# A change to a kernel

A Trainium2 kernel in raw Bass. Each change is traced through the code before it is run; then its result is given, and at the end why.

## The inputs

From the reference program:

~~~python
D_MODEL = 1024
BATCH = 1
SEQ = 256
DEPTH = 1
DEC_BATCH = 8
DEC_SEQ = 4
PAST_LEN = 2048
PAGE_SIZE = 128
POOL_WINDOWS = (2, 4, 8, 16)
POOL_GROUPS = len(POOL_WINDOWS)
POOL_GROUP_DIM = 128
POOL_DIM = POOL_GROUPS * POOL_GROUP_DIM
POOL_BUF = max(POOL_WINDOWS) - 1
N_HEADS = 8
HEAD_DK = 128
HEAD_DV = 128
QK_DIM = N_HEADS * HEAD_DK
V_DIM = N_HEADS * HEAD_DV
CONV_WIDTH = 4
CONV_DIM = 2 * QK_DIM + V_DIM
DELTA_CHUNK = 64
N_GROUPS = 4
EXPERTS_PER_GROUP = 8
N_EXPERTS = N_GROUPS * EXPERTS_PER_GROUP
TOP_K = 2
D_EXPERT = 256
IN_DIM = POOL_DIM + CONV_DIM + 2 * N_HEADS + V_DIM + 2 * D_MODEL
SPLITS = [int(s) for s in np.cumsum([POOL_DIM, CONV_DIM, N_HEADS, N_HEADS, V_DIM, D_MODEL])]
EPS = 1e-6
kernel_name = 'hybrid_pool_gdn_hmoe_step'
_drawn_inputs = setup_inputs
def setup_inputs(seed: int = 0) -> dict:
    key = jax.random.key(seed)
    ks = jax.random.split(key, 28)
    f32 = jnp.float32
    L = DEPTH
    def nrm(k, shape, scale):
        return jax.random.normal(k, shape, f32) * scale
    dt = jax.random.uniform(ks[11], (L, N_HEADS), f32, 0.001, 0.1)
    return {
        'x_prompt': nrm(ks[0], (BATCH, SEQ, D_MODEL), 1.0),
        'x_sample': nrm(ks[1], (DEC_BATCH, DEC_SEQ, D_MODEL), 1.0),
        'cache_pool': nrm(ks[2], (L, DEC_BATCH, POOL_BUF, POOL_DIM), 1.0),
        'cache_conv': nrm(ks[3], (L, DEC_BATCH, CONV_WIDTH - 1, CONV_DIM), 1.0),
        'state_delta': nrm(ks[4], (L, DEC_BATCH, N_HEADS, HEAD_DK, HEAD_DV), 0.3),
        'norm1_w': 1.0 + nrm(ks[5], (L, D_MODEL), 0.02),
        'w_in': nrm(ks[6], (L, D_MODEL, IN_DIM), D_MODEL ** -0.5),
        'w_pool': nrm(ks[7], (L, POOL_GROUPS, POOL_GROUP_DIM, POOL_GROUP_DIM), POOL_GROUP_DIM ** -0.5),
        'pool_scale': 1.0 + nrm(ks[8], (L, POOL_DIM), 0.1),
        'w_conv': nrm(ks[9], (L, CONV_WIDTH, CONV_DIM), CONV_WIDTH ** -0.5),
        'a_log': jnp.log(jax.random.uniform(ks[10], (L, N_HEADS), f32, 1.0, 16.0)),
        'dt_bias': jnp.log(jnp.expm1(dt)),
        'o_norm_w': 1.0 + nrm(ks[12], (L, HEAD_DV), 0.02),
        'w_branch_pool': nrm(ks[13], (L, POOL_DIM, D_MODEL), POOL_DIM ** -0.5),
        'w_branch_delta': nrm(ks[14], (L, V_DIM, D_MODEL), V_DIM ** -0.5),
        'w_out': nrm(ks[15], (L, D_MODEL, D_MODEL), D_MODEL ** -0.5),
        'norm2_w': 1.0 + nrm(ks[16], (L, D_MODEL), 0.02),
        'w_router_group': nrm(ks[17], (L, D_MODEL, N_GROUPS), D_MODEL ** -0.5),
        'b_router_group': nrm(ks[18], (L, N_GROUPS), 0.01),
        'w_router_expert': nrm(ks[19], (L, D_MODEL, N_GROUPS, EXPERTS_PER_GROUP), D_MODEL ** -0.5),
        'b_router_expert': nrm(ks[20], (L, N_GROUPS, EXPERTS_PER_GROUP), 0.01),
        'w_gate': nrm(ks[21], (L, N_EXPERTS, D_MODEL, D_EXPERT), D_MODEL ** -0.5),
        'w_up': nrm(ks[22], (L, N_EXPERTS, D_MODEL, D_EXPERT), D_MODEL ** -0.5),
        'w_down': nrm(ks[23], (L, N_EXPERTS, D_EXPERT, D_MODEL), D_EXPERT ** -0.5),
        'final_norm_w': 1.0 + nrm(ks[24], (D_MODEL,), 0.02),
    }
def setup_inputs(seed=0):
    import zlib
    import numpy as np
    out = dict(_drawn_inputs(seed))
    spreads = {}
    factors = {'b_router_expert': 5.374, 'final_norm_w': 2.856}
    for name, (base, spread) in spreads.items():
        noise = np.random.default_rng([zlib.crc32(name.encode()), seed]).standard_normal(out[name].shape)
        drawn = base * np.exp(spread * noise) if base else spread * noise
        out[name] = __import__('jax').numpy.asarray(drawn.astype(out[name].dtype))
    for name, factor in factors.items():
        out[name] = (out[name] * factor).astype(out[name].dtype)
    return out
~~~

## The kernel

This version passes the check below. Parts that the changes do not touch are left out, as marked.

~~~python
from contextlib import ExitStack
import concourse.bass as bass
from concourse import mybir
F32 = mybir.dt.float32
I32 = mybir.dt.int32
U32 = mybir.dt.uint32
ALU = mybir.AluOpType
ACT = mybir.ActivationFunctionType
AX = mybir.AxisListType
P = 128
D = 1024
KD = D // P
TP = 256
BD, TD = 8, 4
TS = BD * TD
T = TP + TS
TILES = [P, P, TS]
NT = len(TILES)
H = 8
DK = 128
NG = 4
PBUF = 15
CW = 4
NQKV = 3 * H
POOL_C, QKV_C = 0, NG * P
AB_C = QKV_C + NQKV * P
Z_C = AB_C + 2 * H
GATE_C = Z_C + H * P
NE, NGR, EPG = 32, 4, 8
FE = 256
QE = 4
CAP = P // QE
# ... lines 33 to 39 stand in the diff
EPS = 1e-6
SLOT = 8 * 256
RA = 6
PROJ = ([QKV_C + P * c for c in range(NQKV)] + [POOL_C + P * g for g in range(NG)]
        + [Z_C + P * h for h in range(H)] + [GATE_C + P * m for m in range(2 * KD)])
N_V, N_POOL, N_Z, N_GATE, N_PROJ = 2 * H, NQKV, NQKV + NG, NQKV + NG + H, len(PROJ)
IN_ITEMS = N_PROJ // 2
BP_ITEMS, BD_ITEMS, WO_ITEMS = 2, 4, 4
A_ITEMS = IN_ITEMS + BP_ITEMS + BD_ITEMS + WO_ITEMS
QKV_FAST, Z_FAST = range(1, NQKV // 2), range(N_Z // 2, N_GATE // 2)
FAST = (*QKV_FAST, *Z_FAST)
SQUARES_AT = (2, 4, 7, 8)
HT, HK = T // 2, KD // 2
P1, P6, P5, P7, P2, P3, P4 = range(1, 8)
SUM2, SUM4, SUM7, SUM5, SUM6 = range(1, 6)
SLOT_OF = [i % 4 if i < Z_FAST.stop else (2, 3, 0, 1, 4, 5)[i % RA] if i < Z_FAST.stop + RA else i % RA for i in range(A_ITEMS)]
def loads_in(s, upto=A_ITEMS):
    return sum(1 for i in range(upto) if SLOT_OF[i] == s)
def sums_slot(i):
# ... lines 59 to 76 left out
TILE, HALF = 32, P // 2
# ... lines 78 to 99 left out
ORDER = (2, 0, 1)
LOGIT_BANK, RANK_BANK = {2: 6, 0: 7, 1: 6}, {2: 6, 0: 7, 1: 7}
PIECES = [(0, 0), (1, 0), (0, 1), (1, 1), (2, None)]
NY = len(PIECES)
LAST_PIECES = [(t, c) for half in range(2) for c in (2 * half, 2 * half + 1) for t in range(2)] + [(2, None)]
LAST_BACK = (0, 1, 4, 7)
PEEL = 2
FIRST_TURNS, TURN = 1 + NT + 2 * NT, 2 * NT + 1 + NT
def hybrid_step(nc, x_prompt, x_sample, cache_pool, cache_conv, state_delta, norm1_w, w_in, w_pool,
# ... lines 109 to 124 left out
    with ExitStack() as ctx:
# ... lines 126 to 130 left out
        arena = sb("arena", [P, ARENA])
# ... lines 132 to 141 left out
        X = low.take(2 * H * P)
# ... lines 143 to 151 left out
        St = X[:, 2 * 4 * P:2 * H * P].rearrange("p (h v) -> p h v", h=H)
# ... lines 153 to 170 left out
        at = T * 9 + 4 * 32
# ... lines 172 to 197 left out
        ident, ones, triU = [arena[:, kept_at + P * i:kept_at + P * i + P] for i in range(3)]
# ... lines 199 to 214 left out
        zb = X.rearrange("p (g r n) -> p g r n", g=SET, r=2)
# ... lines 216 to 220 left out
        Xc, Yt = by_tile(X[:, 0:2 * H * TILE], TILE), by_tile(X[:, 6 * H * TILE:8 * H * TILE], TILE)
        half = by_tile(X[:, 2 * H * TILE:6 * H * TILE], HALF)
# ... lines 223 to 226 left out
        sc = sb("sc", [P, 768])
        scat = [0]
        def scal(*dims):
# ... lines 230 to 232 left out
            v = sc[:, scat[0]:scat[0] + n]
            scat[0] += n
            assert scat[0] <= 768
            if len(dims) == 2:
                v = v.rearrange("p (a b) -> p a b", a=dims[0])
            return v
        ss1, rs1 = scal(NT), scal(NT)
        ab = scal(NT, 2 * H)
        beta, g_ = scal(NT, H), scal(NT, H)
        t1, t2, t3, t4 = scal(NT, H), scal(NT, H), scal(NT, H), scal(NT, H)
        Gc, Gl = scal(NT, H), scal(NT, H)
        rqk = scal(NT, 2 * H)
        rq, rk = rqk[:, :, 0:H], rqk[:, :, H:2 * H]
        brk, nber, kds, eGl = scal(NT, H), scal(NT, H), scal(NT, H), scal(NT, H)
        nGc = scal(NT, H)
        eGd = scal(H, BD)
        NQ = 7
        qsrc, q4 = scal(NQ * H).rearrange("p (n h) -> p n h", n=NQ), scal(NQ * 2).rearrange("p (n j) -> p n j", n=NQ)
        Gc4, rk4, rq4, beta4, nber4, kds4, qs4 = [q4[:, i, :] for i in range(NQ)]
        oss, orr = scal(NT, H), scal(NT, H)
        gbd = scal(H, BD)
        sb_small = sb("sb_small", [P, 64])
        dtb, alog = sb_small[:, 8:8 + H], sb_small[:, 16:16 + H]
        bmask, invc = sb_small[:, 24:24 + BD], sb_small[:, 32:48]
        U4 = sb("U4", [TS, TS])
        B4 = sb("B4", [TS, TS])
        S4 = sb("S4", [TS, TS])
        qk_at = base_b + KD * T
        b = Cut(qk_at)
        x2 = b.take(2 * D).rearrange("p (n d) -> p n d", n=2)
        x2s = b.take(D // 4)
        slots.append(b.take(SLOT))
        n2_room = b.take(SLOT)
        n2b, n2bs = n2_room[:, 0:D], n2_room[:, D:D + D // 4]
        assert b.at <= qk_at + NQKV * T
        slots.extend(b.take(SLOT) for _ in range(3))
        G = b.take(NT * P).rearrange("p (n s) -> p n s", n=NT)
        back = b.take(T)
        assert b.at <= work0 and len(slots) == N_SLOTS
        x2p = b.take(2 * D).rearrange("p (n k q) -> p n k q", n=2, k=KD)
        x2d = b.take(D // 4).rearrange("p (k q) -> p k q", k=KD)
# ... lines 274 to 279 stand in the diff
        slots.append(b.take(SLOT))
        slots.append(n2_room)
        slots.append(arena[:, base_b:base_b + SLOT])
        slots.append(b.take(SLOT))
        assert b.at <= kept_at, (b.at, kept_at)
        sg = arena[:, base_b + SLOT:base_b + SLOT + FE]
        assert base_b + SLOT + FE <= qk_at
        act_ = h2T.rearrange("p k t -> p (k t)")[:, SLOT:SLOT + FE]
        fnb, fnbs = slots[SPARES[1]][:, 0:D], slots[SPARES[1]][:, D:D + D // 4]
        fn_row = slots[SPARES[2]][0:1, 0:D]
        wr_room = sb("wr", [P, KD * RW])
        wr = wr_room[:, :].rearrange("p (k n) -> p k n", k=KD)
        rb_ = sb("rb_", [P, RW])
        late_room = sb("late_room", [P, NT * 264 + 3 * P])
        r = late_room[:, 0:NT * 264].rearrange("p (t n) -> p t n", t=NT)
        mi = sb("mi", [P, NT, 16], U32)
        e0 = sb("e0", [P, NE])
        over = sb("over", [P, ROUNDS])
        more_i = sb("more_i", [P, 1], I32)
        strU, column_no, same_tok = [late_room[:, NT * 264 + P * i:NT * 264 + P * i + P] for i in range(3)]
        Gw = [late_room[:, P * i:P * i + P] for i in (4, 5)] + [wr_room[:, 0:P]]
        second = [wr_room[:, P:2 * P], strU, triU]
        dn_home = (late_room[:, 0:D // 2], sc[:, 256:256 + D // 2])
        def dn(at, n):
            half = at * 2 // D
            return dn_home[half][:, at - D // 2 * half:at - D // 2 * half + n]
        kept = sb("kept", [P, 3 * 2 * NT])
        w12, cf, cc = [kept[:, 2 * NT * i:2 * NT * i + 2 * NT].rearrange("p (t k) -> p t k", t=NT) for i in range(3)]
        place = sb("place", [P, 1])
        homes = [Sd[:, 0], Sd[:, 1], rows_d, rbd_room, late_room[:, 0:BD * P]] + [stage[:, BD * P * i:BD * P * i + BD * P] for i in range(3)]
        state = [v if i < 2 else (v.rearrange("p r h i -> p (r h i)") if i == 2 else v).rearrange("p (b v) -> p b v", b=BD)
                 for i, v in enumerate(homes)]
        rcat = [0]
        def rcut(*dims):
            n = 1
            for d in dims:
                n *= d
            v = r[:, :, rcat[0]:rcat[0] + n]
            rcat[0] += n
            assert rcat[0] <= r.shape[2]
            return v.rearrange("p t (a b) -> p t a b", a=dims[0]) if len(dims) == 2 else v
        lg, mxg, mxe, pen = rcut(RW), rcut(8), rcut(8), rcut(NGR)
# ... lines 322 to 328 stand in the diff
        tail_mid = sb_small[:, 5:7]
        def last_place(t, c):
            return x2s if t == 2 else x2[:, t, 256 * c:256 * c + 256]
        class Sems(dict):
            def __missing__(self, n):
                self[n] = sem(n)
                return self[n]
        S = Sems()
        ring_in = [sem(f"ring_in{i}") for i in range(N_SLOTS + 1)] + [S["x_in1"], S["x_in2"], sem("ring_in_base"), S["sd_out"]]
        def item_read(i):
            if i < IN_ITEMS:
                return S["proj"], product(i, P4) if i in FAST else chunk(2 * i + 1)
            i -= IN_ITEMS
            if i < BP_ITEMS:
                return S["bp_pe"], 4 * (i + 1)
            i -= BP_ITEMS
            if i < BD_ITEMS:
                return S["bd_pe"], delta_product(i, P4)
            return S["wo_pe"], len(WO_STEPS)
# ... lines 348 to 354 left out
        def added(i, k):
            return NT + len((SUM2, SUM4, SUM7, SUM5, SUM6)) * FAST.index(i) + k
        def weights_summed(i, k):
            return 1 + 4 * FAST.index(i) + k
# ... lines 359 to 393 left out
        def _(sp):
# ... lines 395 to 399 left out
            def diagonal_blocks():
# ... lines 401 to 413 left out
                sp.dma_start(X[:, 0:2 * H * TILE], x_image).then_inc(S["diag"], 16)
# ... lines 415 to 449 left out
            for i in range(A_ITEMS):
# ... lines 451 to 480 left out
                if i == RA + 13:
                    sp.wait_ge(S["memsets"], 1)
                    sp.dma_start(x_image, X[:, 0:2 * H * TILE]).then_inc(S["diag"], 16)
# ... lines 484 to 493 left out
                if i in STORE_AT:
                    store_states(STORE_AT.index(i))
# ... lines 496 to 527 left out
            part_load(1, w_up, QE + 1, SPARES[1])
            sp.wait_ge(S["bd_dve"], KD + 1)
            part_load(1, w_down, QE, EARLY_DOWN)
            for e, s in enumerate(ODD_GATES):
                sp.wait_ge(S["wo_pe"], WO_STEPS.index((1, WO_SLOTS.index(s))) + 1)
                part_load(1, w_gate, QE + e, s)
            part_load(1, w_up, QE + 3, SPARES[3])
            sp.wait_ge(S["xp_pool"], len(WO_STEPS))
            part_load(1, w_up, QE + 2, SPARES[2])
            sp.wait_ge(S["lgt"], NT)
            part_load(1, w_up, QE, SPARES[0])
            def pair_loads(i, ahead):
                first, then = (i % (QUADS // 2)) * (2 * QE), (ahead % (QUADS // 2)) * (2 * QE)
                gates(2 * i + 2, then, 0)
                if isinstance(i, int) and i == 0:
                    downs(1, first + QE)
                    ups(2, then)
                    gates(3, then + QE, 1)
                else:
                    ups(2 * i + 1, first + QE)
                    downs(2 * i + 1, first + QE)
                    gates(2 * i + 3, then + QE, 1)
# ... lines 550 to 556 left out
            last = ((end - 1) % (QUADS // 2)) * (2 * QE) + QE
# ... lines 558 to 573 left out
        def _(pool):
            chain = [0]
            def link(ins):
                chain[0] += 1
                ins.then_inc(S["pool_chain"], 1)
                pool.wait_ge(S["pool_chain"], chain[0])
            def fill(view, parts, pattern, base, mult, op, keep=1.0, other=0.0):
                link(nc.gpsimd.memset(view, keep))
                link(nc.gpsimd.affine_select(out=view, in_=view, compare_op=op, fill=other, base=base,
                                             pattern=pattern, channel_multiplier=mult))
            link(nc.gpsimd.memset(ident, 1.0))
            link(nc.gpsimd.memset(ones, 1.0))
            nc.gpsimd.affine_select(out=ident, in_=ident, compare_op=ALU.is_equal, fill=0.0, base=0,
                                    pattern=[[1, P]], channel_multiplier=-1).then_inc(S["masks"], 1)
            fill(triU, P, [[1, P]], 0, -1, ALU.is_ge)
            fill(above, P, [[1, P]], 0, -1, ALU.is_ge, 0.0, NEVER)
            for u in (U4, B4, S4):
                link(nc.gpsimd.memset(u[:, :], 1.0))
                v = u[:, :].rearrange("p (b t) -> p b t", t=TD)
                link(nc.gpsimd.affine_select(out=v, in_=v, compare_op=ALU.is_ge, fill=0.0, base=0,
                                             pattern=[[-TD, BD], [0, TD]], channel_multiplier=1))
                link(nc.gpsimd.affine_select(out=v, in_=v, compare_op=ALU.is_ge, fill=0.0, base=TD - 1,
                                             pattern=[[TD, BD], [0, TD]], channel_multiplier=-1))
            for u, b0 in ((U4, 0), (S4, -1)):
                link(nc.gpsimd.affine_select(out=u[:, :], in_=u[:, :], compare_op=ALU.is_ge, fill=0.0, base=b0,
                                             pattern=[[1, TS]], channel_multiplier=-1))
            link(nc.gpsimd.memset(lower, 1.0))
            link(nc.gpsimd.memset(lower[:, TILE // 2:TILE], 0.0))
            for q in range(7, 0, -1):
                v = lower[:, 0:TILE // 2]
                link(nc.gpsimd.affine_select(out=v, in_=v, compare_op=ALU.is_ge, fill=float(q % 2 == 0), base=-16 * q,
                                             pattern=[[0, TILE // 2]], channel_multiplier=1))
            link(nc.gpsimd.memset(bmask, 1.0))
            link(nc.gpsimd.affine_select(out=bmask, in_=bmask, compare_op=ALU.is_ge, fill=0.0, base=0,
                                         pattern=[[-TD, BD]], channel_multiplier=1))
            link(nc.gpsimd.affine_select(out=bmask, in_=bmask, compare_op=ALU.is_ge, fill=0.0, base=TD - 1,
                                         pattern=[[TD, BD]], channel_multiplier=-1))
            link(nc.gpsimd.memset(one_of_32, 0.0))
            link(nc.gpsimd.affine_select(out=one_of_32, in_=one_of_32, compare_op=ALU.not_equal, fill=1.0, base=0,
                                         pattern=[[1, 4], [-1, 32]], channel_multiplier=0))
            link(nc.gpsimd.memset(eye4, 0.0))
            for q in range(P // TS):
                link(nc.gpsimd.affine_select(out=eye4, in_=eye4, compare_op=ALU.not_equal, fill=1.0, base=-TS * q,
                                             pattern=[[-1, TS]], channel_multiplier=1))
            link(nc.gpsimd.iota(invc, pattern=[[1, 16]], base=1, channel_multiplier=0,
                                allow_small_or_imprecise_dtypes=True))
            link(nc.gpsimd.iota(e0[:, :], pattern=[[1, NE]], base=0, channel_multiplier=0,
                                allow_small_or_imprecise_dtypes=True))
            link(nc.gpsimd.iota(over[:, :], pattern=[[CAP, ROUNDS]], base=0, channel_multiplier=0,
                                allow_small_or_imprecise_dtypes=True))
            nc.gpsimd.iota(place[:, :], pattern=[[1, 1]], base=0, channel_multiplier=1,
                           allow_small_or_imprecise_dtypes=True).then_inc(S["masks"], 1)
# ... lines 626 to 633 left out
            def sum_weights(i):
# ... lines 635 to 638 left out
                before = [j for j in FAST if j < i and sums_slot(j) == sums_slot(i)]
                if before:
                    pool.wait_ge(S["proj"], product(before[-1], P4))
# ... lines 642 to 685 left out
            nc.gpsimd.memset(X, 0.0).then_inc(S["memsets"], 1)
# ... lines 687 to 690 left out
            nc.gpsimd.affine_select(out=xd, in_=xd, compare_op=ALU.not_equal, fill=1.0, base=0,
                                    pattern=[[1, 16], [-1, 16]], channel_multiplier=0).then_inc(S["memsets"], 1)
# ... lines 693 to 720 left out
            nc.gpsimd.memset(X[:, 2 * H * TILE:6 * H * TILE], 0.0).then_inc(S["memsets"], 1)
            pool.wait_ge(S["sub_done"], 1)
            for h in range(H):
                nc.gpsimd.tensor_tensor(state[h], state[h], eGd[:, h, :].unsqueeze(2).to_broadcast([P, BD, P]),
                                        ALU.mult).then_inc(S["sd_mul"], 1)
            def sum_delta_weights(j):
                item = IN_ITEMS + BP_ITEMS + j
                w = slots[SLOT_OF[item]].rearrange("p (k n) -> p k n", k=KD)
                a11, a12, a21, a22 = w[:, 0:HK, 0:P], w[:, HK:KD, 0:P], w[:, 0:HK, P:2 * P], w[:, HK:KD, P:2 * P]
                s1, s2, s3, s4 = [delta_sums(j)[:, i] for i in range(4)]
                pool.wait_ge(ring_in[SLOT_OF[item]], 16 * loads_in(SLOT_OF[item], item + 1))
                if j >= 2:
                    pool.wait_ge(S["bd_pe"], delta_product(j - 2, P4))
                nc.gpsimd.tensor_tensor(s1, a21, a22, ALU.add).then_inc(S["cols"], 1)
                pool.wait_ge(S["cols"], delta_summed(j, 1))
                nc.gpsimd.tensor_tensor(s2, s1, a11, ALU.subtract).then_inc(S["cols"], 1)
                nc.gpsimd.tensor_tensor(s3, a11, a21, ALU.subtract).then_inc(S["cols"], 1)
                pool.wait_ge(S["cols"], delta_summed(j, 2))
                nc.gpsimd.tensor_tensor(s4, a12, s2, ALU.subtract).then_inc(S["cols"], 1)
            pool.wait_ge(S["y_pe"], 3)
            pool.wait_ge(S["merge"], N_MERGE)
            sum_delta_weights(0)
# ... lines 743 to 748 stand in the diff
                link(nc.gpsimd.affine_select(out=same_tok[:, :], in_=same_tok[:, :], compare_op=ALU.not_equal, fill=1.0,
                                             base=shift, pattern=[[-1, P]], channel_multiplier=1))
            pool.wait_ge(S["misc_in"], 16 * 5)
            link(nc.gpsimd.memset(wr[:, :, NGR:8], 0.0))
            nc.gpsimd.memset(rb_[:, NGR:8], LOW).then_inc(S["cols"], 1)
            for j in range(1, BD_ITEMS):
                sum_delta_weights(j)
            pool.wait_ge(S["y_done"], N_Y)
            pool.wait_ge(S["nb_in"], 16 * 5)
            for n, (t, j) in enumerate(WO_STEPS):
                pool.wait_ge(S["wo_dve"], n + 1)
                if t == 2:
                    nc.gpsimd.tensor_tensor(x2d, x2s.rearrange("p (q k) -> p k q", k=KD), n2bs.rearrange("p (q k) -> p k q", k=KD),
                                            ALU.mult).then_inc(S["xp_pool"], 1)
                else:
                    cols = slice(256 * j, 256 * j + 256)
                    nc.gpsimd.tensor_tensor(x2p[:, t, :, TS * j:TS * j + TS], x2[:, t, cols].rearrange("p (q k) -> p k q", k=KD),
                                            n2b[:, cols].rearrange("p (q k) -> p k q", k=KD), ALU.mult).then_inc(S["xp_pool"], 1)
# ... lines 767 to 772 left out
        def _(act):
            chain = [0]
            def link(ins):
                chain[0] += 1
                ins.then_inc(S["act_chain"], 1)
                act.wait_ge(S["act_chain"], chain[0])
# ... lines 779 to 788 left out
            def x_root(t):
                act.wait_ge(S["sums"], ORDER.index(t) + 1)
# ... lines 791 to 1019 left out
            def step_square(n):
# ... lines 1021 to 1023 left out
                nc.scalar.activation(xgT_room[:, 256 * (n % 4):256 * (n % 4) + 256], src, ACT.Square,
# ... lines 1025 to 1034 left out
            def root(t):
                act.wait_ge(S["z_dve"], 2 * ORDER.index(t) + 1)
                nc.scalar.activation(rs1[:, t:t + 1], rs1[:, t:t + 1], ACT.Sqrt).then_inc(S["z_root"], 1)
            def scale_rows(t):
                act.wait_ge(S["z_dve"], 2 * ORDER.index(t) + 2)
# ... lines 1040 to 1135 left out
            before = end * (2 * NY) - NY
            def square(to, src, room, added):
                act.wait_ge(S["m_yadd"], before + added)
# ... lines 1139 to 1146 left out
            for t in range(2):
                square(lead[:, t:t + 1], x2[:, t, 0:512], xgT_room[:, 512 * t:512 * t + 512], 3 + t)
            act.wait_ge(S["m_dn1"], end * 2 + 1)
            nc.scalar.activation(dn(768, 256), ps[3][:, 0:256], ACT.Copy).then_inc(S["m_dnA"], 1)
            for j in range(4, 8):
                t, c = LAST_PIECES[j]
                act.wait_ge(S["wo_sq"], len(WO_STEPS) + 2)
                square((tail_mid if c == 2 else tail_sq)[:, t:t + 1], last_place(t, c),
                       xgT_room[:, 256 * (j - 4):256 * (j - 4) + 256], j + 1)
# ... lines 1156 to 1167 left out
        def _(pe):
# ... lines 1169 to 1172 left out
            def warm(n):
                for _ in range(n):
                    last = mm(ps[5][:, T:T + P], ones, ident, start=True, stop=True)
# ... lines 1176 to 1181 left out
            def scale_rows_out(t):
                m = TILES[t]
                pe.wait_ge(S["xn"], ORDER.index(t) + 2)
                mm(ps[t][:, T:T + m], ones[0:m, :], rs_diag[0:m, t, 0:m], start=True, stop=True).then_inc(S["x_t"], 1)
# ... lines 1186 to 1210 left out
            def block_product(to, left, right, first=True):
                for k in range(HK):
                    last = mm(to[:, 0:HT], left[:, k, :], right[:, k, :], start=(first and k == 0), stop=(k == HK - 1),
                              skip_group_check=True)
# ... lines 1215 to 1289 left out
            def decay_sums():
                bank = ps[7][:, T:T + 192]
                pe.wait_ge(S["g_done"], 1)
                for t in range(2):
                    mm(bank[:, 64 + 8 * t:72 + 8 * t], triU, g_[:, t], start=False, stop=True, skip_group_check=True)
                    mm(bank[:, 96 + 8 * t:104 + 8 * t], ones, g_[:, t], start=False, stop=True, skip_group_check=True)
                mm(bank[0:TS, 80:88], U4[:, :], g_[0:TS, 2], start=False, stop=True, skip_group_check=True)
                mm(bank[0:TS, 112:120], B4[:, :], g_[0:TS, 2], start=False, stop=True, skip_group_check=True)
                mm(bank[:, 128:192], ones[0:TS, :], gbd[0:TS].rearrange("p h b -> p (h b)"),
                   start=False, stop=True, skip_group_check=True).then_inc(S["pe_G"], 1)
            def nothing():
                pass
            for i in QKV_FAST:
# ... lines 1303 to 1310 left out
                if i in SQUARES_AT:
                    squares(SQUARES_AT.index(i))
# ... lines 1313 to 1360 left out
            def sample_rows():
                pe.wait_ge(S["decrb"], 3)
                pe.wait_ge(S["wp_ev"], NG)
                for g, own in enumerate(QUAD):
                    mm(ps[7][own, 0:6 * TS], ones[0:TS, 0:TS], rbd[:, g].rearrange("p r j i -> p (r j i)"), start=True, stop=True)
# ... lines 1366 to 1583 left out
            early, late = range(NG // 2), range(NG // 2, NG)
# ... lines 1585 to 1589 left out
            branch_pool(0, late)
# ... lines 1591 to 1595 left out
            branch_pool(1, late)
# ... lines 1597 to 1611 left out
            branch_pool(4, late)
# ... lines 1613 to 1618 left out
            def delta_block(bank, left, right, first=True):
                for k in range(HK):
                    last = mm(bank[:, 0:HT], left[:, k, :], right[:, k, :], start=(first and k == 0), stop=(k == HK - 1),
                              skip_group_check=True)
# ... lines 1623 to 1653 left out
            def wo_half(n, ks):
                t, j = WO_STEPS[n]
                bank = ps[4 + n % 2]
                for k in ks:
                    if n == 0:
                        pe.wait_ge(S["bd_dve"], k + 1)
                    if t == 2:
                        for q in range(WO_ITEMS):
                            w = slots[SLOT_OF[A_ITEMS - WO_ITEMS + q]].rearrange("p (k n) -> p k n", k=KD)
                            last = mm(bank[TS * q:TS * q + TS, 0:256], merged[:, k, TP:T], w[:, k, :],
                                      start=(k == 0), stop=(k == KD - 1))
                    else:
                        w = slots[SLOT_OF[A_ITEMS - WO_ITEMS + j]].rearrange("p (k n) -> p k n", k=KD)
                        last = mm(bank[:, 0:256], merged[:, k, P * t:P * t + P], w[:, k, :],
# ... lines 1668 to 1677 left out
                last.then_inc(S["h2_t"], 1)
            def step_logits(n):
                t, j = WO_STEPS[n]
                if n <= LAST_STEP - 1:
                    pe.wait_ge(S["h2_ev"], n + 1)
                else:
                    pe.wait_ge(S["h2_last"], 1)
                if n == 0:
                    pe.wait_ge(S["bd_dve"], KD + 1)
                chunks = range(KD) if t == 2 else (2 * j, 2 * j + 1)
                for k in chunks:
                    for own in ([slice(TS * g, TS * g + TS) for g in range(4)] if t == 2 else [slice(0, P)]):
                        last = mm(ps[LOGIT_BANK[t]][own, 0:RW], h2T[:, k, P * t:P * t + TILES[t]], wr[:, k, :],
                                  start=(k == 0), stop=(k == KD - 1))
                if chunks[-1] == KD - 1:
                    last.then_inc(S["lgt"], 1)
            def step_rank(t, earlier, own):
                bank = ps[RANK_BANK[t]]
                before = ORDER[:ORDER.index(t)]
# ... lines 1697 to 1709 stand in the diff
                    to = ps[k // 4][:, P * (k % 4):P * (k % 4) + P]
                    if t == 2:
                        for g in range(4):
                            own = slice(TS * g, TS * g + TS)
                            ins = mm(to[own, :], x2d[own, k, :], G[own, 2, :],
                                     start=(first and k % 4 == 0), stop=(last_tile and k % 4 == 3), skip_group_check=True)
                    else:
                        ins = mm(to, x2p[:, t, k, :], G[:, t, :],
                                 start=(first and k % 4 == 0), stop=(last_tile and k % 4 == 3), skip_group_check=True)
                    if last_tile and k % 4 == 3:
                        ins.then_inc(S[f"m_g{k // 4}"], 1)
            def sample_squares(n):
                if n == 1:
                    pe.wait_ge(S["wo_sq"], 1)
                else:
                    pe.wait_ge(S["wo_sq"], len(WO_STEPS) + len(LAST_PIECES) - 2)
                mm(ps[7][:, 0:1], same_tok[:, :], oss[:, 2, 0:1] if n == 1 else tail_sq[:, 2:3],
                   start=True, stop=True).then_inc(S["ssq_pe"], 1)
            for n in range(len(WO_STEPS)):
# ... lines 1729 to 1742 left out
                if n == 6:
                    pe.wait_ge(S["seating"], 2)
# ... lines 1745 to 1751 left out
            pe.wait_ge(S["seating"], 4)
# ... lines 1753 to 1764 left out
            def rank_totals():
                for s in ORDER:
                    m = TILES[s]
                    last = mm(ps[6][:, 0:NE], ones[0:m, :], picks[0:m, s, :], start=(s == ORDER[0]), stop=(s == ORDER[-1]))
# ... lines 1769 to 1772 left out
            def loaded(table, i, u):
                n = i + 1 if table in (EVEN_GATES, ODD_GATES) else 2 * i + u + 1
                for s in table:
                    base = loads_in(s) if s < RA else 0
# ... lines 1777 to 1782 left out
                    if (s in UPS or s == DOWNS[0]) and not (isinstance(n, int) and n == 1):
                        base -= 1
                    pe.wait_ge(ring_in[s], (n + base) * 16)
            def products(i, u, table, to):
                w = [slots[s].rearrange("p (k n) -> p k n", k=KD) for s in table]
                for k in range(KD):
                    if table in (EVEN_GATES, ODD_GATES) and k == 4:
                        pe.wait_ge(S["m_xg1"], 2 * i + u + 1)
                    for e in range(QE):
                        last = mm(to[CAP * e:CAP * e + CAP, 0:FE], xgT[:, k, CAP * e:CAP * e + CAP], w[e][:, k, :],
# ... lines 1793 to 1816 left out
            def final_weights():
                pe.wait_ge(S["nb_in"], 16 * 6)
                pe.wait_ge(S["m_sg"], 2 * PEEL)
                for c in range(2):
                    for at in (0, 256):
                        last = mm(ps[c][:, at:at + 256], ones[0:1, :], fn_row[:, 512 * c + at:512 * c + at + 256],
                                  start=True, stop=True)
                    last.then_inc(S["lgt"], 1)
                for g in range(4):
                    last = mm(ps[2][TS * g:TS * g + TS, FE:2 * FE], ones[0:1, 0:TS], fn_row[:, 256 * g:256 * g + 256],
# ... lines 1827 to 1834 left out
            def down_half(u, table, half):
                for c in range(2):
                    for e in range(QE):
                        w = slots[table[e]].rearrange("p (c n) -> p c n", c=2)
                        last = mm(ps[5 + half][CAP * e:CAP * e + CAP, :], actT[:, c, CAP * e:CAP * e + CAP],
                                  w[:, c, 512 * half:512 * half + 512], start=(c == 0), stop=(c == 1))
                last.then_inc(S[f"m_dn{half}"], 1)
            def way_back(q, u, pieces):
                for j in pieces:
                    t, half = PIECES[j]
                    bank = ps[4 if (NY * u + j) % 2 else 7]
# ... lines 1846 to 1851 left out
                    if t == 2:
                        for g in range(4):
                            last = mm(bank[TS * g:TS * g + TS, 0:256], back[:, TP:T], dn(256 * g, 256),
                                      start=True, stop=True)
                    else:
                        last = mm(bank[:, :], back[:, P * t:P * t + P], dn(512 * half, 512),
                                  start=True, stop=True)
                    last.then_inc(S["m_y"], 1)
            def last_down(half, part, c):
                bank = ps[((5, 2), (6, 3))[half][part]]
                at = 512 * half + 256 * part
                for e in range(QE):
                    w = slots[LAST_DOWNS[e]].rearrange("p (c n) -> p c n", c=2)
                    last = mm(bank[CAP * e:CAP * e + CAP, 0:256], actT[:, c, CAP * e:CAP * e + CAP],
                              w[:, c, at:at + 256], start=(c == 0), stop=(c == 1))
                return last
            def last_back(q, pieces):
                for j in pieces:
                    t, c = LAST_PIECES[j]
                    bank = ps[LAST_BACK[j % 4]]
                    if j >= 4:
                        pe.wait_ge(S["m_yadd"], (q + 1) * NY + (j - 3))
                    if t == 2:
                        for g in range(4):
                            last = mm(bank[TS * g:TS * g + TS, 0:256], back[:, TP:T], dn(256 * g, 256),
                                      start=True, stop=True)
                    else:
                        last = mm(bank[:, 0:256], back[:, P * t:P * t + P], dn(256 * c, 256),
# ... lines 1880 to 1910 left out
            def last_pair(i):
# ... lines 1912 to 1931 left out
                pe.wait_ge(S["last_in0"], 16 * QE)
# ... lines 1933 to 1937 left out
                pe.wait_ge(S["last_in1"], 16 * QE)
# ... lines 1939 to 1945 left out
                pe.wait_ge(S["ab_in"], 16 * (3 + QE))
# ... lines 1947 to 1964 left out
        def _(dve):
            V = nc.vector
            chain = [0]
            def link(ins):
                chain[0] += 1
                ins.then_inc(S["dve_chain"], 1)
                dve.wait_ge(S["dve_chain"], chain[0])
            def last_as(ins, s, v):
                ins.then_inc(S[s], 1)
                dve.wait_ge(S[s], v)
            def spread(v, m, n):
                return v.unsqueeze(2).to_broadcast([m, v.shape[1], n])
            last_as(V.memset(sc[:, :], 1.0), "xn", 1)
            def x_mean(t):
                m = TILES[t]
                dve.wait_ge(S["sq_sum"], ORDER.index(t) + 1)
                V.tensor_scalar(rs1[0:m, t:t + 1], ss1[0:m, t:t + 1], 1.0 / D, EPS, ALU.mult, ALU.add).then_inc(S["sums"], 1)
            def x_scale(t):
                m = TILES[t]
                dve.wait_ge(S["root_tap"], ORDER.index(t) + 1)
                link(V.reciprocal(rs1[0:m, t:t + 1], rs1[0:m, t:t + 1]))
                V.tensor_scalar(rs_diag[0:m, t, 0:m], ident[0:m, 0:m], rs1[0:m, t:t + 1], None, ALU.mult).then_inc(S["xn"], 1)
            def x_scale_rows(t):
                dve.wait_ge(S["x_t"], ORDER.index(t) + 1)
# ... lines 1989 to 1999 left out
            last_as(V.tensor_copy(smallT[:, 0:117], ps[7][:, T:T + 117]), "small_ev", 1)
# ... lines 2001 to 2020 left out
            def conv(n, first, last=CW - 1):
# ... lines 2022 to 2024 left out
                for j in range(first, last + 1):
                    ins = V.scalar_tensor_tensor(c, e[:, j:j + NACC], smallT[:, NQKV * j + n:NQKV * j + n + 1], c,
# ... lines 2027 to 2031 left out
            def later_tokens(n, src, bank):
                e = E[n % 3]
                dve.wait_ge(S["raw_cp"], n - 2)
                V.tensor_tensor(e[:, CW - 1 + HT:CE], src[:, 0:TP - HT], bank[:, 0:TP - HT], ALU.add)
                return V.tensor_tensor(e[:, CE:EW].rearrange("p (b r) -> p b r", b=BD)[:, :, CW - 1:],
                                       src[:, TP - HT:HT].rearrange("p (b t) -> p b t", b=BD),
                                       bank[:, TP - HT:HT].rearrange("p (b t) -> p b t", b=BD), ALU.add)
# ... lines 2039 to 2048 left out
            def add_u7(i):
                u4, bank = pair_parts(i)[:, 2], pair_banks(i)[1]
                dve.wait_ge(S["proj"], product(i, P7))
                dve.wait_ge(S["sums"], added(i, SUM4))
                if i in Z_FAST:
                    ins = V.tensor_tensor(zT[:, 2 * i + 1 - N_Z, HT:T], u4, bank[:, 0:HT], ALU.add)
                else:
                    ins = later_tokens(2 * i + 1, u4, bank)
                ins.then_inc(S["sums"], 1)
            def add_u5(i):
                u2, bank = pair_parts(i)[:, 1], pair_banks(i)[0]
                dve.wait_ge(S["proj"], product(i, P3))
                if i in Z_FAST:
                    ins = V.tensor_tensor(zT[:, 2 * i - N_Z, HT:T], u2, bank[:, 0:HT], ALU.add)
                else:
                    ins = later_tokens(2 * i, u2, bank)
                ins.then_inc(S["sums"], 1)
            def add_u6(i):
                u2, bank = pair_parts(i)[:, 1], pair_banks(i)[1]
                to = zT[:, 2 * i + 1 - N_Z, 0:HT] if i in Z_FAST else E[(2 * i + 1) % 3][:, CW - 1:CW - 1 + HT]
                dve.wait_ge(S["proj"], product(i, P4))
                V.tensor_tensor(to, u2, bank[:, 0:HT], ALU.add).then_inc(S["sums"], 1)
# ... lines 2071 to 2107 left out
            def decays_in():
                bank = ps[7][:, T:T + 192]
                dve.wait_ge(S["pe_G"], 1)
                dve.wait_ge(S["g_done"], 1)
                for t, m in enumerate(TILES):
                    link(V.tensor_copy(Gc[0:m, t, :], bank[0:m, 64 + 8 * t:72 + 8 * t]))
                    link(V.tensor_copy(Gl[0:m, t, :], bank[0:m, 96 + 8 * t:104 + 8 * t]))
            def decays_end():
                bank = ps[7][:, T:T + 192]
                link(V.tensor_copy(eGd, bank[:, 128:192].rearrange("p (h b) -> p h b", h=H)))
# ... lines 2118 to 2121 left out
            def squares_by_token():
                dve.wait_ge(S["ssd"], 5)
                for t, m in enumerate(TILES):
# ... lines 2125 to 2127 left out
                    link(V.tensor_scalar(q, by_head[:, 0:2, :], float(DK), EPS * DK, ALU.mult, ALU.add))
# ... lines 2129 to 2187 left out
            def window(g):
# ... lines 2189 to 2203 left out
                last_as(V.scalar_tensor_tensor(pooled[:, g, TP:T].rearrange("p (b t) -> p b t", b=BD), new(src), 1.0 / w,
# ... lines 2205 to 2224 left out
            def prep(h):
# ... lines 2226 to 2230 left out
                for c in range(2):
                    for j, (to, by) in enumerate(((aqT, Dt[:, P * c:P * c + P]), (AT, AT[:, 2 * h + c, :]))):
                        ins = V.scalar_tensor_tensor(to[:, 2 * h + c, :], products[:, TP * c + P * j:TP * c + P * j + P],
# ... lines 2234 to 2268 left out
            def sample_values():
# ... lines 2270 to 2274 left out
                last_as(V.tensor_copy(vnq, quads(ps[7][:, 0:2 * P])), "decdve", 8)
# ... lines 2276 to 2326 left out
            for i in range(1, 16):
# ... lines 2328 to 2330 left out
                ins = V.tensor_reduce(xd[:, i, 0:i], pr, AX.X, ALU.add)
# ... lines 2332 to 2335 left out
            def tiles_flipped():
                dve.wait_ge(S["diag"], 16 * 19)
                V.transpose(XTc.rearrange("p g c -> p (g c)"), X[:, 0:2 * H * TILE]).then_inc(S["xt_ev"], 1)
# ... lines 2339 to 2373 left out
            def scan_r(n):
# ... lines 2375 to 2378 left out
                ins = V.tensor_tensor(by_head(R4), by_head(ps[2][:, :]), spread(beta[:, c, own], P, P), ALU.mult)
                if c == 1:
                    link(ins)
                    dve.wait_ge(S["ks_pe"], hg + 1)
                    for i in range(SET):
                        at = slice(P * i, P * i + P)
                        ins = V.scalar_tensor_tensor(R4[:, at], ps[0][:, at], nber[:, c, SET * hg + i:SET * hg + i + 1], R4[:, at],
# ... lines 2386 to 2393 left out
            def scan_s(n):
# ... lines 2395 to 2398 left out
                else:
                    for i in range(SET):
                        h = SET * hg + i
                        ins = V.scalar_tensor_tensor(St[:, h, :], St[:, h, :], eGl[:, 1, h:h + 1], ps[6][:, P * i:P * i + P],
# ... lines 2403 to 2519 left out
                V.scalar_tensor_tensor(v, ps[4 + n % 2][:, 0:256], 0.5, v, ALU.mult, ALU.add).then_inc(S["wo_dve"], 1)
            def row_scale(t):
# ... lines 2522 to 2528 left out
                dve.wait_ge(S["z_root"], ORDER.index(t) + 1)
                V.reciprocal(rs1[:, t:t + 1], rs1[:, t:t + 1]).then_inc(S["z_dve"], 1)
                dve.wait_ge(S["z_dve"], 2 * ORDER.index(t) + 2)
            def lead_sum(t):
                dve.wait_ge(S["wo_sq"], 4 * t + 4)
                link(V.tensor_reduce(lead[:, t:t + 1], oss[:, t, 0:WO_ITEMS - 1], AX.X, ALU.add))
                link(V.tensor_scalar(lead[:, t:t + 1], lead[:, t:t + 1], D * EPS, None, ALU.add))
            def pick(t):
                dve.wait_ge(S["lgt"], ORDER.index(t) + 1)
                link(V.scalar_tensor_tensor(lg[:, t, :], ps[LOGIT_BANK[t]][:, 0:RW], rs1[:, t:t + 1], rb_[:, :],
                                            ALU.mult, ALU.add))
                link(V.max(mxg[:, t, :], lg[:, t, 0:8]))
                link(V.max_index(mi[:, t, 0:8], mxg[:, t, :], lg[:, t, 0:8]))
                link(V.tensor_scalar(pen[:, t, :], e0[:, 0:NGR], mi[:, t, 0:1], LOW, ALU.not_equal, ALU.mult))
                le = lg[:, t, 8:RW].rearrange("p (g e) -> p g e", g=NGR)
                link(V.tensor_tensor(le, le, spread(pen[:, t, :], P, EPG), ALU.add))
                link(V.max(mxe[:, t, :], lg[:, t, 8:RW]))
                link(V.max_index(mi[:, t, 8:16], mxe[:, t, :], lg[:, t, 8:RW]))
                link(V.tensor_tensor(oh[:, t], e0[:, :].unsqueeze(1).to_broadcast([P, 2, NE]), spread(mi[:, t, 8:10], P, NE),
                                     ALU.is_equal))
                V.tensor_tensor(picks[:, t, :], oh[:, t, 0, :], oh[:, t, 1, :], ALU.add).then_inc(S["seating"], 1)
            def seat(t):
# ... lines 2551 to 2564 stand in the diff
                    row_scale(2)
                if n == 2:
                    pick(2)
                if n == 4:
                    seat(2).then_inc(S["m_G"], 1)
                    lead_sum(0)
                if n == 5:
                    row_scale(0)
                    pick(0)
                if n == 6:
                    seat(0).then_inc(S["m_G"], 1)
                if n == 7:
                    lead_sum(1)
            dve.wait_ge(S["h2_t"], len(WO_STEPS))
            V.tensor_copy(h2T[:, KD - 2:KD, P:2 * P], ps[2 + LAST_STEP % 2][:, 0:256].rearrange("p (c t) -> p c t", c=2)).then_inc(S["h2_last"], 1)
            row_scale(1)
            pick(1)
            seat(1).then_inc(S["m_G"], 1)
            V.tensor_tensor(eg4, lg[:, :, 0:NGR], mxg[:, :, 0:1].to_broadcast([P, NT, NGR]), ALU.subtract).then_inc(S["rt_d"], 1)
            V.tensor_tensor(ed, mxe[:, :, 1:2], mxe[:, :, 0:1], ALU.subtract).then_inc(S["rt_d"], 1)
            def wait_from(s, v):
                if not isinstance(v, int) or v >= 1:
                    dve.wait_ge(s, v)
            def rows_in(q):
                dve.wait_ge(S["m_g0"], q + 1)
# ... lines 2590 to 2595 stand in the diff
            link(V.scalar_tensor_tensor(cf, rnd, float(NE * CAP - CAP), spot, ALU.mult, ALU.add))
            dve.wait_ge(S["rt_e"], 2)
            link(V.tensor_reduce(pg, eg4, AX.X, ALU.add))
            link(V.tensor_scalar(w12[:, :, 1:2], ed, 1.0, None, ALU.add))
            link(V.tensor_tensor(w12[:, :, 0:1], w12[:, :, 1:2], pg, ALU.mult))
            link(V.reciprocal(w12[:, :, 0:1], w12[:, :, 0:1]))
            V.tensor_tensor(w12[:, :, 1:2], w12[:, :, 0:1], ed, ALU.mult).then_inc(S["rt_d"], 1)
            dve.wait_ge(S["ranked"], NT + 1)
            link(V.tensor_reduce(cnt, ps[6][:, 0:NE], AX.X, ALU.max))
            link(V.tensor_tensor(itc, cnt.to_broadcast([P, ROUNDS]), over[:, :], ALU.is_gt))
            link(V.tensor_reduce(itf, itc, AX.X, ALU.add))
            V.tensor_scalar(more_i[:, :], itf, float(QUADS // 2), -float(QUADS // 2), ALU.mult, ALU.add).then_inc(S["route"], 1)
            def seats_of_next(src, turns):
                V.tensor_scalar(cc, src, float(P), None, ALU.subtract).then_inc(S["turns"], 1)
                dve.wait_ge(S["turns"], turns + 1)
                for t in ORDER:
                    V.tensor_scalar(G[:, t, :], column_no[:, :], cc[:, t, 0:1], None, ALU.is_equal).then_inc(S["turns"], 1)
                dve.wait_ge(S["turns"], turns + (1 + NT))
                for t in ORDER:
                    ins = V.scalar_tensor_tensor(G[:, t, :], column_no[:, :], cc[:, t, 1:2], G[:, t, :], ALU.is_equal, ALU.add)
                ins.then_inc(S["m_G"], 1)
            def seat_weights(src, turns):
                for t in ORDER:
                    m = TILES[t]
                    for k, to in ((0, Gw[t][0:m, :]), (1, second[t][0:m, :])):
                        V.tensor_scalar(to, column_no[0:m, :], src[0:m, t, k:k + 1], w12[0:m, t, k:k + 1], ALU.is_equal,
                                        ALU.mult).then_inc(S["turns"], 1)
                dve.wait_ge(S["turns"], turns + 2 * NT)
                for t in ORDER:
                    m = TILES[t]
                    ins = V.tensor_tensor(Gw[t][0:m, :], Gw[t][0:m, :], second[t][0:m, :], ALU.add)
# ... lines 2627 to 2637 left out
            def add_pieces(q, u, pieces):
                for j in pieces:
                    t, half = PIECES[j]
                    bank = ps[4 if (NY * u + j) % 2 else 7]
                    dve.wait_ge(S["m_y"], q * NY + (j + 1))
                    v = x2s if t == 2 else x2[:, t, 512 * half:512 * half + 512]
                    V.tensor_tensor(v, v, bank[:, 0:v.shape[1]], ALU.add).then_inc(S["m_yadd"], 1)
# ... lines 2645 to 2738 left out
~~~

## The check

Each version is built for the chip and then run in the instruction-level simulator with its race detector on. The run must end, and the outputs must be finite and agree with the reference within bounds. A version can fail by a data race, a semaphore race, a deadlock, NaN or inf, wrong values, a read of memory that it has not written, or a refusal by the build. The simulator fills memory that was never written with NaN and refuses most reads of bytes that still belong to an earlier tile. The race detector takes semaphore waits and drains, with what follows from them, as order. Queue order serves between TensorE's matmuls and transposes, except in the row-tile case below; on another engine it does not order a compute instruction's write after an earlier compute instruction's read, whatever the distance. It also counts as data races, when nothing orders them, two engines on one PSUM bank and 32-partition quadrant, reads included; two matmuls from different row tiles of one tiling mode into one bank and quadrant; and two Pool instructions in which different Q7 cores both read or both write the same 16 partitions, the cores being counted from each operand's start partition. A wait on an engine's compute instruction covers its earlier compute instructions. Most reads of SBUF or PSUM bytes last written under another tensor's name are refused, padding included.

## Change 1, to the kernel above

~~~diff
--- before.py
+++ after.py
@@ -33,7 +33,7 @@
 ROUNDS = -(-T // CAP)
 QUADS = NE // QE
 MORE_MAX = (ROUNDS - 1) * QUADS // 2
-FAR = 1.0e6
+STEP = 1024
 NEVER = -1.0e30
 LOW = -3.0e38
 RW = 8 + NE
@@ -274,6 +274,7 @@
         h2T = b.take(KD * T).rearrange("p (k t) -> p k t", k=KD)
         xgT_room = b.take(KD * P)
         xgT = xgT_room.rearrange("p (k t) -> p k t", k=KD)
+        seat_code, expert_code = xgT_room[:, 5 * P:6 * P], xgT_room[:, 5 * P - NE:5 * P]
         actT = b.take(FE).rearrange("p (c t) -> p c t", c=2)
         assert b.at <= b_end, (b.at, b_end)
         slots.append(h2T.rearrange("p k t -> p (k t)")[:, 0:SLOT])
@@ -322,7 +323,7 @@
         oh, prode = rcut(2, NE), rcut(2, NE)
         picks = rcut(NE)
         eg4, ed, pg = rcut(NGR), rcut(1), rcut(1)
-        rank, spot, late, near, rnd = rcut(2), rcut(2), rcut(2), rcut(2), rcut(2)
+        code, rank, spot, rnd = rcut(2), rcut(2), rcut(2), rcut(2)
         full = rcut(2, ROUNDS - 1)
         cnt, itf, itc = sb_small[:, 1:2], sb_small[:, 2:3], sb_small[:, 48:48 + ROUNDS]
         lead, tail_sq = sb_small[:, 3:5], sb_small[:, 57:61]
@@ -743,6 +744,10 @@
             pool.wait_ge(S["sd_out"], 16 * H)
             fill(strU[:, :], P, [[1, P]], -1, -1, ALU.is_ge)
             link(nc.gpsimd.iota(column_no[:, :], pattern=[[1, P]], base=0, channel_multiplier=0,
+                                allow_small_or_imprecise_dtypes=True))
+            link(nc.gpsimd.iota(seat_code.rearrange("p (e c) -> p e c", e=QE), pattern=[[STEP, QE], [1, CAP]], base=0,
+                                channel_multiplier=0, allow_small_or_imprecise_dtypes=True))
+            link(nc.gpsimd.iota(expert_code, pattern=[[STEP // P, NE]], base=0, channel_multiplier=0,
                                 allow_small_or_imprecise_dtypes=True))
             link(nc.gpsimd.memset(same_tok[:, :], 0.0))
             for shift in range(-P + TS, P, TS):
@@ -1697,13 +1702,15 @@
                 if own:
                     pe.wait_ge(S["seating"], 2 * ORDER.index(t) + 1)
                 if earlier:
+                    mm(bank[:, 0:NE], ones, expert_code, start=True, stop=False, skip_group_check=True)
                     for s in before:
                         m = TILES[s]
-                        mm(bank[:, 0:NE], ones[0:m, :], picks[0:m, s, :], start=(s == before[0]), stop=False)
+                        mm(bank[:, 0:NE], ones[0:m, :], picks[0:m, s, :], start=False, stop=False, skip_group_check=True)
                 if own:
                     m = TILES[t]
                     for at in range(0, P, m):
-                        last = mm(bank[at:at + m, 0:NE], strU[0:m, 0:m], picks[0:m, t, :], start=(not before), stop=True)
+                        last = mm(bank[at:at + m, 0:NE], strU[0:m, 0:m], picks[0:m, t, :], start=False, stop=True,
+                                  skip_group_check=True)
                     last.then_inc(S["ranked"], 1)
             def gathers(t, first=False, last_tile=False):
                 for k in range(KD):
@@ -2551,14 +2558,9 @@
                 dve.wait_ge(S["ranked"], ORDER.index(t) + 1)
                 link(V.tensor_tensor(prode[:, t], oh[:, t], ps[RANK_BANK[t]][:, 0:NE].unsqueeze(1).to_broadcast([P, 2, NE]),
                                      ALU.mult))
-                last_as(V.tensor_reduce(rank[:, t, :], prode[:, t], AX.X, ALU.add), "seating", 2 * ORDER.index(t) + 2)
-                link(V.scalar_tensor_tensor(spot[:, t, :], mi[:, t, 8:10], float(CAP), rank[:, t, :], ALU.mult, ALU.add))
-                link(V.tensor_scalar(late[:, t, :], rank[:, t, :], float(CAP), FAR, ALU.is_ge, ALU.mult))
-                link(V.tensor_tensor(near[:, t, :], spot[:, t, :], late[:, t, :], ALU.add))
-                return seat_rows(t, near)
-            def seat_rows(t, seats):
-                link(V.tensor_scalar(G[:, t, :], column_no[:, :], seats[:, t, 0:1], None, ALU.is_equal))
-                return V.scalar_tensor_tensor(G[:, t, :], column_no[:, :], seats[:, t, 1:2], G[:, t, :], ALU.is_equal, ALU.add)
+                last_as(V.tensor_reduce(code[:, t, :], prode[:, t], AX.X, ALU.add), "seating", 2 * ORDER.index(t) + 2)
+                link(V.tensor_scalar(G[:, t, :], seat_code, code[:, t, 0:1], None, ALU.is_equal))
+                return V.scalar_tensor_tensor(G[:, t, :], seat_code, code[:, t, 1:2], G[:, t, :], ALU.is_equal, ALU.add)
             for n in range(len(WO_STEPS)):
                 step_evac(n)
                 if n == 1:
@@ -2590,6 +2592,8 @@
                 wait_from(S["m_up"], q)
                 V.tensor_copy(xgT[:, 0:4, :].rearrange("p k t -> p (k t)"), ps[0][:, :]).then_inc(S["m_xg0"], 1)
             rows_in(0)
+            link(V.scalar_tensor_tensor(rank, mi[:, :, 8:10], -float(STEP), code, ALU.mult, ALU.add))
+            link(V.scalar_tensor_tensor(spot, mi[:, :, 8:10], float(CAP), rank, ALU.mult, ALU.add))
             link(V.tensor_tensor(full, rank.unsqueeze(3).to_broadcast([P, NT, 2, ROUNDS - 1]),
                                  over[:, 1:].unsqueeze(1).unsqueeze(1).to_broadcast([P, NT, 2, ROUNDS - 1]), ALU.is_ge))
             link(V.tensor_reduce(rnd, full, AX.X, ALU.add))
~~~

### Trace

1. Hunks in order.
- Constants: `FAR` goes and `STEP = 1024` comes.
- Views: `seat_code` is `xgT_room` columns 640:768 and `expert_code` is columns 608:640.
- `rcut` list: `late` and `near` go and `code` comes.
- Pool: two linked iotas fill the two new views.
- PE `step_rank`: a new matmul `ones` x `expert_code` with start=True goes into `ps[RANK_BANK[t]]` columns 0:32. The others become start=False.
- DVE `seat`: the reduction lands in `code`, and G compares `seat_code` with `code`. `spot`, `late`, `near` and `seat_rows` go.
- DVE after `rows_in(0)`: `rank` and `spot` are formed for all tiles.

2. Do the codes carry the right numbers? `expert_code` is 8e, since STEP // P = 8. Summed over 128 rows of ones it gives 1024e, at most 31744, exact in fp32. Counts stay at or below 288, below 1024, so codes of two experts never meet. `seat_code` at column 32e + c holds 1024e + c for e in 0..3 and c in 0..31. It equals a code only for an expert below 4 with rank below 32, the seats that `near` selected before. The arithmetic agrees.

3. Is `rank` recovered? `mi[:, :, 8:10]` times -1024 plus `code` gives the count. `mi` is uint32, as in the removed `spot` line, and VectorE converts it to fp32. Both new instructions are linked, so `spot` and `full` read finished values. Each `code` write is followed by its "seating" wait through `last_as`.

4. Room in `r`: 40+8+8+4+64+64+32+4+1+1 = 226, then code, rank, spot, rnd take 8 and `full` takes 2 x 8 = 16, in total 250 of 264. `Gw` overlays part of this, but the `spot` and `rnd` reads end in linked instructions before `seat_weights`. Nothing is lost there.

5. PSUM bits. The new start=True matmul writes 128 partitions, so it clears all four quadrants of the bank and sets columns 0:32. For t = 2 the four matmuls at partitions 0, 32, 64, 96 then add. For t = 0 and t = 1 the earlier tiles and the own tile add. The Trainium skill's PSUM page gives this rule: bits cleared over bank x quadrants, then adding where set.
Does every tile run the `earlier` branch, in particular t = 2, whose `before` is empty? The calls lie in left-out lines, so this stays open. If t = 2 passes earlier and own together, the wait on "seating" 1 precedes the write over its logits in bank 6.

6. Who else writes columns 608:768 of `xgT_room`? In the ACT block, `step_square` has
`nc.scalar.activation(xgT_room[:, 256 * (n % 4):256 * (n % 4) + 256], src, ACT.Square,`
For n = 0 this is 0:256, for n = 1 256:512, for n = 2 512:768, for n = 3 768:1024, for n = 4 0:256, for n = 6 512:768 again. The slice for n = 2 and n = 6 contains all of `expert_code` and all of `seat_code`.

7. Do n = 2 and n = 6 occur? `WO_STEPS` has nine entries by its tiles: four each for t = 0 and t = 1, one for t = 2. `lead_sum` waits `S["wo_sq"], 4 * t + 4`, 4 for tile 0 and 8 for tile 1, and the sample tile's square is waited for at 1. That matches one increment per step: n = 0 for the sample, n = 1..3 as the first three of tile 0, n = 4..7 next. So both squares appear to run; the exact calls are left out.

8. Could the squares come before the iotas, so that the codes survive? Pool issues the iotas with `link`, then calls `sum_delta_weights(j)` for j = 1..3. The delta branch's PE products need those sums, and the output product waits on `S["bd_dve"]`. The squares consume output-product steps, so they follow the iotas. The codes are written first and squared over later; no printed line rewrites them.

9. Are the reads ordered against the squares? DVE runs `seat(2)` at n = 4, which waits "ranked" 1 and then reads `seat_code`. The `wo_sq` wait of 4 in `lead_sum(0)` comes only after `seat(2)` in that same branch. ACT may be writing square 2 before, during or after the read, unless an unseen line orders it.
At n = 6, `step_evac(6)` comes first and then `seat(0)`. Its "wo_dve" increment releases the step's square; the exact wait inside `step_square` is left out, but Pool's parallel consumer waits `n + 1`. ACT's write of 512:768 for n = 6 then runs beside DVE's `seat_code` read in `seat(0)`. No printed wait of `seat(0)` covers ACT's square 6: "ranked" comes from PE, whose rank wait is on "seating".

10. Does PE get an order? `step_rank` waits only on "seating" in its own lines, which DVE increments after `pick`. `pick(0)` follows `row_scale(0)` and its `z_root` wait, which could cover squares issued earlier on ACT, square 2 perhaps. It cannot cover square 6. The tile 1 `expert_code` read has no printed wait on it either.

11. If every pair happened to be ordered, the content would still be wrong. After square 2 the columns hold squared activations, so G for later tiles would match almost nothing and the 1024e term would be a sum of squares. That is finite but wrong, a second fault behind the first.

12. Other new accesses: the iotas write SBUF on Pool, each linked, with no PSUM operand. Whether an earlier phase still uses the bytes under `xgT_room` at that time lies in left-out lines. Later `rows_in` overwrites cover the xgT room after the last seat read: the first copy takes columns 0:512, and the second half waits in unseen lines.

13. Weighing. The arithmetic and the bank handling hold. The new tables sit inside the scratch that the ACT squares rotate through. The square of step 6 against DVE's read in `seat(0)`, and square 2 against `seat(2)`, lack a printed order, so the race detector should report first. Wrong values would follow if the unseen waits ordered them. The forecast is a data race on columns 512:768 of `xgT_room`.

Verdict before the run: it fails with a data race (chance of passing: 6 in 100).

### Result

The version failed with a data race.

~~~text
RaceCondition: Single-core race (core 0)
WRITE(arena) without proper synchronization with prior op READ(arena) which is PE instruction #1592, but this WRITE is only synchronized with PE instructions through #1589.
Prior Instruction I-3929 :  PE Matmult wait:S[seating]>=3 out=[dt.float32@ps7_set:[[512, 128], [1, 32]]] in=[dt.float32@arena_set+45312:[[50560, 128], [1, 32]], dt.float32@arena_set+50304:[[50560, 128], [1, 128]]] start_tensor_calc=True stop_tensor_calc=False tile_size=(128, 128) tile_position=(0, 0) 
Current Instruction I-1678 : ACT Activation wait:S[wo_dve]>=7 out=[dt.float32@arena_set+45216:[[50560, 128], [1, 256]], dt.float32@sc_set+557:[[768, 128], [1, 1]]] in=[dt.float32@arena_set+28160:[[50560, 128], [1, 256]], 0, 1, 0] func=ActivationFunctionType.Square  update:S[wo_sq]++1
~~~

## Trying a fix

Step 6 found this overlap and step 10 the missing PE order. Matmult I-3929 reads `expert_code` (`arena` 45312, 32 columns); Activation I-1678 (`S[wo_dve]` >= 7) is square 6, overwriting 45216 to 45471. Its synchronization reaches PE #1589, while the read is #1592. Both tables need other columns.

~~~diff
--- before.py
+++ after.py
@@ -275,5 +275,5 @@
         xgT_room = b.take(KD * P)
         xgT = xgT_room.rearrange("p (k t) -> p k t", k=KD)
-        seat_code, expert_code = xgT_room[:, 5 * P:6 * P], xgT_room[:, 5 * P - NE:5 * P]
+        seat_code, expert_code = sc[:, 5 * P:6 * P], sc[:, 5 * P - NE:5 * P]
         actT = b.take(FE).rearrange("p (c t) -> p c t", c=2)
         assert b.at <= b_end, (b.at, b_end)
~~~

In `sc` the tables take 608:768: `gbd` ends at 660, the rest is unallocated, and `oss` and `orr` stop at 596. `decay_sums` reads `gbd` before `eGd` forms, likely ordering Pool's overwrite. The later `dn` writes reuse these columns, likely after the gathers behind `m_G`. Risks are an unseen `gbd` reader and the bank start for tile 2, left open in step 5. Passing is more likely than not. Chance of passing: 80 in 100.

The patched version passed the check.

The run confirms that the tables survive at `sc` 608:768 and that its unseen orders hold: Pool's iotas after the `gbd` reads, the `dn` writes after the table reads. The try had guessed at both, since some of the lines that decide them are left out. It does not show behaviour on a chip, where the patched version was not run. The patch cures the fault by moving both tables out of the squares' scratch. It adds no wait and gives up no hunk.

## Why change 1 failed

The rule, from the check's text and the message: a write over bytes that another engine reads earlier must be ordered after that read, by semaphore waits or drains and what follows from them. The skill's architecture page calls unsynced concurrent access to the same memory a real hazard, so a chip is exposed too.

Before the change the rank matmuls read `ones`, `strU` and `picks`, and `seat` compared with `column_no` in `late_room`. None of these lies in `xgT_room`, so the squares could rotate through it with no seat or rank read to wait for.

The trace in hindsight. The forecast was right. Steps 6 and 7 decided it: the rotating slice `256 * (n % 4)` covers both tables for n = 2 and n = 6.

Step 13 names DVE's reads in `seat(0)` and `seat(2)`, while the message names PE's `expert_code` read for tile 0. Step 10 reached that engine but looked at PE's waits; the missing one is on ACT's write.

The message settles step 9's unseen wait (`wo_dve>=7`) and step 7's guess that square 6 runs. The pass of the patched version settles step 5's doubt about tile 2: its values agree with the reference. Step 11's second fault, the lost contents, goes with the same move. Step 8 rested partly on left-out lines.

To carry over. When a constant table is placed in a scratch room, list every other writer of its bytes, also those after the table's last read. A write between the fill and the last read loses the contents. A write before the fill must be ordered before it, and a write after a read on another engine must be ordered after that read, by waits or drains, directly or through other engines.
